# A change to a kernel

A Trainium2 kernel in raw Bass. Each change is traced through the code before it is run; then its result is given, and at the end why.

## The inputs

From the reference program:

~~~python
D_MODEL = 1024
BATCH = 1
SEQ = 128
DEPTH = 1
DEC_BATCH = 1
DEC_SEQ = 512
PAST_LEN = 128
GRID_W = 64
N_HEADS = 6
HEAD_DIM = 64
V_DIM = 2 * HEAD_DIM
ATTN_QK_WIDTH = N_HEADS * 2 * HEAD_DIM
ATTN_V_WIDTH = N_HEADS * V_DIM
N_FOURIER_GROUPS = 4
FOURIER_GROUP_DIM = 64
FOURIER_WIDTH = N_FOURIER_GROUPS * FOURIER_GROUP_DIM
IN_WIDTH = 2 * ATTN_QK_WIDTH + ATTN_V_WIDTH + FOURIER_WIDTH + 2 * D_MODEL
N_EXPERTS = 16
CAPACITY_FACTOR = 2
D_FF = 2816
ROPE_THETA = 10000.0
Q_BLOCK = 128
EPS = 1e-6
SUBLN_EPS = 1e-5
N_MOD = 6
kernel_name = 'hybrid_diffusion_diffattn_fnet_ec'
_drawn_inputs = setup_inputs
def setup_inputs(seed: int = 0) -> dict:
    key = jax.random.key(seed)
    ks = jax.random.split(key, 32)
    f32 = jnp.float32
    nrm = lambda k, shape, s: jax.random.normal(k, shape, f32) * s
    return {
        'x_prompt': nrm(ks[0], (BATCH, SEQ, D_MODEL), 1.0),
        'x_sample': nrm(ks[1], (DEC_BATCH, DEC_SEQ, D_MODEL), 1.0),
        'c': nrm(ks[2], (DEC_BATCH, D_MODEL), 1.0),
        'cache_k': nrm(ks[3], (DEC_BATCH, DEPTH, N_HEADS, PAST_LEN, 2 * HEAD_DIM), 1.0),
        'cache_v': nrm(ks[4], (DEC_BATCH, DEPTH, N_HEADS, PAST_LEN, V_DIM), 1.0),
        'c_ctx': nrm(ks[5], (D_MODEL,), 1.0),
        'w_mod': nrm(ks[6], (DEPTH, D_MODEL, N_MOD * D_MODEL), 0.5 * D_MODEL ** -0.5),
        'b_mod': nrm(ks[7], (DEPTH, N_MOD * D_MODEL), 0.02),
        'g_pre_mix': 1.0 + nrm(ks[8], (DEPTH, D_MODEL), 0.02),
        'g_post_mix': 1.0 + nrm(ks[9], (DEPTH, D_MODEL), 0.02),
        'g_pre_ffn': 1.0 + nrm(ks[10], (DEPTH, D_MODEL), 0.02),
        'g_post_ffn': 1.0 + nrm(ks[11], (DEPTH, D_MODEL), 0.02),
        'w_in': nrm(ks[12], (DEPTH, D_MODEL, IN_WIDTH), D_MODEL ** -0.5),
        'lam_q1': nrm(ks[13], (DEPTH, HEAD_DIM), 0.1),
        'lam_k1': nrm(ks[14], (DEPTH, HEAD_DIM), 0.1),
        'lam_q2': nrm(ks[15], (DEPTH, HEAD_DIM), 0.1),
        'lam_k2': nrm(ks[16], (DEPTH, HEAD_DIM), 0.1),
        'g_subln': 1.0 + nrm(ks[17], (DEPTH, V_DIM), 0.02),
        'w_proj_attn': nrm(ks[18], (DEPTH, ATTN_V_WIDTH, D_MODEL), ATTN_V_WIDTH ** -0.5),
        'w_proj_fourier': nrm(ks[19], (DEPTH, FOURIER_WIDTH, D_MODEL), FOURIER_WIDTH ** -0.5),
        'w_out': nrm(ks[20], (DEPTH, D_MODEL, D_MODEL), D_MODEL ** -0.5),
        'w_router': nrm(ks[21], (DEPTH, D_MODEL, N_EXPERTS), D_MODEL ** -0.5),
        'w_gate': nrm(ks[22], (DEPTH, N_EXPERTS, D_MODEL, D_FF), D_MODEL ** -0.5),
        'w_up': nrm(ks[23], (DEPTH, N_EXPERTS, D_MODEL, D_FF), D_MODEL ** -0.5),
        'w_down': nrm(ks[24], (DEPTH, N_EXPERTS, D_FF, D_MODEL), D_FF ** -0.5),
    }
def setup_inputs(seed=0):
    import zlib
    import numpy as np
    out = dict(_drawn_inputs(seed))
    spreads = {}
    factors = {'g_post_ffn': 8.0, 'lam_k1': 2.902, 'lam_k2': 2.874, 'g_subln': 3.295}
    for name, (base, spread) in spreads.items():
        noise = np.random.default_rng([zlib.crc32(name.encode()), seed]).standard_normal(out[name].shape)
        drawn = base * np.exp(spread * noise) if base else spread * noise
        out[name] = __import__('jax').numpy.asarray(drawn.astype(out[name].dtype))
    for name, factor in factors.items():
        out[name] = (out[name] * factor).astype(out[name].dtype)
    return out
~~~

## The kernel

This version passes the check below. Parts that the changes do not touch are left out, as marked.

~~~python
from contextlib import ExitStack
import math
import numpy as np
import concourse.bass as bass
from concourse import mybir
F32 = mybir.dt.float32
F32R = mybir.dt.float32r
U32 = mybir.dt.uint32
I32 = mybir.dt.int32
ALU = mybir.AluOpType
ACT = mybir.ActivationFunctionType
AXX = mybir.AxisListType.X
P = 128
D = 1024
KD = D // P
LAT = 512
CTX = 128
TOK = LAT + CTX
NT = TOK // P
NL = LAT // P
H = 6
DH = 64
# ... lines 23 to 29 left out
E_ = 16
# ... lines 31 to 35 left out
CL = 2 * LAT // E_
CC = 2 * CTX // E_
CT = CL + CC
NMOD = 6
NMB = 6
NB = (NMOD * D - NMB * 512) // P
NH = NB // 2
# ... lines 43 to 48 left out
CP = 96
# ... lines 50 to 52 left out
def constants():
    tok = np.arange(LAT)
    half = DH // 4
    fr = 10000.0 ** (-np.arange(half) / half)
    ang = np.stack([np.outer(tok // GRID_W, fr), np.outer(tok % GRID_W, fr)], 1)
    cos = np.repeat(np.cos(ang)[:, :, None, :], 2, 2)
    sin = np.stack([-np.sin(ang), np.sin(ang)], 2)
    rope = np.stack([cos.reshape(LAT, DH), sin.reshape(LAT, DH)], 1)
    def dft(n):
        a = 2 * np.pi * (np.outer(np.arange(n), np.arange(n)) % n) / n
        return np.cos(a), np.sin(a)
    def seq(n):
        c, s = dft(n)
        return np.stack([c, s], 1) / math.sqrt(n * FD)
    c, s = dft(FD)
    chan = np.concatenate([np.kron(np.eye(2), c), np.kron(np.eye(2), -s)], 1)
# ... lines 69 to 76 stand in the diff
        return np.asarray(v, dtype=np.float32).reshape(-1, P).T
    parts = [np.eye(P, dtype=np.float32)]
    parts += [col(i[n]) for n in ("b_mod", "g_pre_mix", "g_post_mix", "g_pre_ffn", "g_post_ffn", "c", "c_ctx", "g_subln")]
    return np.concatenate(parts, 1)
def lam_rows(i):
    lam = np.concatenate([np.asarray(i[n])[0] for n in ("lam_q1", "lam_k1", "lam_q2", "lam_k2")])
    return np.tile(lam, (P, 1))
def router_blocks(w_router):
    return np.asarray(w_router)[0].reshape(KD, P, E_).transpose(1, 0, 2).reshape(P, KD * E_)
# ... lines 86 to 117 left out
def modulation_rows(w_mod):
    rows = np.asarray(w_mod)[0][:, NMB * 512:].T.reshape(NH, 2, P, D).transpose(0, 2, 1, 3)
    return np.ascontiguousarray(rows).reshape(NH, P, 2 * D)
def condition_rows(i):
    rows = np.concatenate([np.asarray(i["c"]).reshape(-1), np.asarray(i["c_ctx"]).reshape(-1)])
    return np.tile(rows, (P, 1))
def program(nc, a, o):
# ... lines 125 to 127 left out
    with ExitStack() as ctx:
        def at(name, off, shape, dt=F32):
            return nc.alloc_sbuf_tensor_at(name, shape, dt, offset=SB0 + off)
        def sem(name):
            return ctx.enter_context(nc.semaphore(name))
        ps = ctx.enter_context(nc.psum_tensor("ps", [P, 8, 512], F32))
        xn_dram = nc.dram_tensor("xn_dram", [4 * TOK, 256], F32)
        ysum_dram = nc.dram_tensor("ysum_dram", [TOK, D], F32)
        x1_dram = nc.dram_tensor("x1_dram", [2 * TOK, 512], F32)
        gg_dram = nc.dram_tensor("gg_dram", [2 * KD, P], F32)
        RING = 135168
# ... lines 139 to 145 left out
        x1 = at("x1", RING, [P, NT, D])
# ... lines 147 to 217 left out
        xe = at("xe", E0, [P, 3, 256])
        xs = at("xs", E0 + 47104, [P, 3, 256])
        fG = at("fG", E0 + 11264, [E_, 3, 4, 32])
        yrA, yrB = at("yrA", E0 + 4096, [P, 512]), at("yrB", E0 + 6144, [P, 512])
        xeT = at("xeT", E0 + 8192, [P, KD, CP])
# ... lines 223 to 235 left out
        idx_r, idxR = at("idx_r", E0 + 52032, [CT, 1], I32), at("idxR", E0 + 52064, [CT, E_], I32)
        idx_sB = [at(f"idx_sB{n}", E0 + 51936 + 32 * n, [CC, 1], I32) for n in range(2)]
# ... lines 238 to 250 stand in the diff
            off = S0[0]
            S0[0] += (int(np.prod(shape[1:])) * 4 + 31) // 32 * 32
            return at(name, off, shape, dt)
        par = small("par", [P, 225])
        ident, pT = par[:, 0:P], par[:, P:P + 97]
        w_r = small("w_r", [P, KD, E_])
        modT = small("modT", [P, NMOD * KD, 2])
        A1, A2 = small("A1", [P, 2, KD]), small("A2", [P, 2, KD])
# ... lines 259 to 263 left out
        ss2, rs2 = small("ss2", [P, NT]), small("rs2", [P, NT])
# ... lines 265 to 268 left out
        idxT = small("idxT", [P, 3, E_], I32)
        idx_g = [small(f"idx_g{g}", [P, 1], I32) for g in range(3)]
        assert SB0 + S0[0] <= 229344, S0[0]
        G_PRE_MIX, G_POST_MIX, G_PRE_FFN, G_POST_FFN, C_COL = 48, 56, 64, 72, 80
        SH1, SC1, GT1, SH2, SC2, GT2 = (KD * i for i in range(NMOD))
# ... lines 274 to 305 left out
        y_done, y_used, x1_ready, x1_sq, x1_T = (
            sem(n) for n in ("y_done", "y_used", "x1_ready", "x1_sq", "x1_T"))
        h2_a, h2_v, lg_done, lneg_ready, lexp_ready, aff_ready, affT_done, affT_used = (
            sem(n) for n in ("h2_a", "h2_v", "lg_done", "lneg_ready", "lexp_ready", "aff_ready", "affT_done", "affT_used"))
        x2_stored = [sem(f"x2_stored{i}") for i in range(2)]
# ... lines 311 to 315 left out
        yb_low, yb_high = sem("yb_low"), sem("yb_high")
        w_ld = [sem(f"w_ld{i}") for i in range(RS)]
# ... lines 318 to 326 stand in the diff
        f_sq, f_ready, out_stored, prompt_stored = (sem(n) for n in ("f_sq", "f_ready", "out_stored", "prompt_stored"))
        ctx_summed, ld_f, ld_half = sem("ctx_summed"), sem("ld_f"), sem("ld_half")
# ... lines 329 to 335 left out
        x_mul, x_add = sem("x_mul"), sem("x_add")
        N_M1 = 4
        ROUND = [0, 2, 1, 3] + list(range(4, NMB))
        INP = [FW] + 6 * [HALF]
# ... lines 340 to 347 stand in the diff
            return slab[i] if i < 3 else slab_x if i == 3 else slab_y
        UNITS = [("f", 0, c, t) for t in (0, NL) for c in range(2)]
# ... lines 350 to 358 left out
        QK = [u for u, x in enumerate(UNITS) if x[0] in "qk"]
# ... lines 360 to 428 left out
        def home(t):
            return t if t == NL else NL - 1 - t
# ... lines 431 to 437 left out
        def val(e, per, c):
            return e[0] * per + (e[1] * per + c)
# ... lines 440 to 463 left out
        def weights(x):
# ... lines 465 to 467 left out
            m, half = pair_of[x]
# ... lines 469 to 497 left out
        def _(sp):
            sp.dma_start(par[:, :], a["small"]).then_inc(ld_par, 16)
            for t in TILES:
                src = a["x_prompt"][0] if t == NL else a["x_sample"][0, t * P:(t + 1) * P]
                sp.dma_start(x1[:, home(t), :], src).then_inc(ld_x[t], 16)
# ... lines 503 to 578 left out
            for t in LATE:
                src = a["x_prompt"][0] if t == NL else a["x_sample"][0, t * P:(t + 1) * P]
                sp.dma_start(x1[:, home(t), :], src).then_inc(ld_x[t], 16)
# ... lines 582 to 588 left out
            for n, pair in enumerate(PAIR_W):
                kind, e, G, k = pair[0]
                if n == 2:
                    sp.wait_ge(mg_ev, KD)
                    sp.dma_start(order[:, :], a["order"]).then_inc(ld_order, 16)
# ... lines 594 to 605 stand in the diff
                if n == 4 * PAIRS:
                    sp.wait_ge(gg_stored, 16)
                    rows = gg_dram[0:KD, :].rearrange("(o k) p -> o (k p)", o=1)
                    sp.dma_start(gg_l[:, :], rows.to_broadcast([P, D])).then_inc(gg_loaded, 16)
# ... lines 610 to 618 left out
                if n == RS - 1:
                    sp.wait_ge(y_used, NT)
# ... lines 621 to 633 left out
        def _(pool):
# ... lines 635 to 661 left out
            for g in range(NG):
                pool.wait_ge(o_mean, g + 1)
                n = len(GROUPS[g])
                link(pool.tensor_scalar(o_rs[:, g, 0:n], o_rs[:, g, 0:n], 1.0 / (2 * DH), SUB_EPS, ALU.mult, ALU.add))
                pool.tensor_tensor(o_rs[:, g, 0:n], o_rs[:, g, 0:n], mhalf[:, :].to_broadcast([P, n]),
                                   ALU.pow).then_inc(o_rstd, 1)
            def gather(g, done):
                rows = xn_dram[0:4 * LAT, :] if g < 2 else xn_dram[:, :]
                pool.indirect_dma_start(xe[:, g, :], None, rows,
                                        bass.IndirectOffsetOnAxis(ap=idx_g[g][:, :], axis=0)).then_inc(done, 16)
            def residual_stored(t):
# ... lines 673 to 678 stand in the diff
                rstd(rs2[:, i:i + 1], ss2[:, i:i + 1], D, EPS).then_inc(row_rs, 1)
                pool.wait_ge(xq_ready, i + 1)
                dst = xn_dram[4 * t * P:4 * (t + 1) * P, :].rearrange("(p x) d -> p (x d)", x=4)
                pool.dma_start(dst, xq[i % 2][:, :]).then_inc(x2_stored[i % 2], 16)
# ... lines 683 to 690 stand in the diff
            def scatter():
                pool.indirect_dma_start(ysum_dram[:, :], bass.IndirectOffsetOnAxis(ap=idx_r[:, :], axis=0), yr[0:CT, :], None,
                                        compute_op=ALU.add).then_inc(scattered, 16)
# ... lines 694 to 700 stand in the diff
            first_rows(1)
            pool.wait_ge(tab_set, 1)
            pool.wait_ge(gg_set, 1)
            pool.dma_start(gg_dram[:, :], ggT[:, :]).then_inc(gg_stored, 16)
            with pool.Fori(0, E_ - 2) as e:
                pool.wait_ge(xs_ready, e + 2)
# ... lines 707 to 713 stand in the diff
                pool.wait_ge(scattered, e * 16 + NT * 16)
                pool.sem_inc(pool_turn, 1)
# ... lines 716 to 769 left out
        def _(pe):
            def mm(out, lhsT, rhs, first, last, **kw):
                return pe.matmul(out, lhsT, rhs, start=first, stop=last, **kw)
# ... lines 773 to 949 left out
            def gate_piece(n):
                m, j, x, k = PIECES[n]
                half, s = 6 * m + 2 * j + x, 2 * m + j
# ... lines 953 to 1016 left out
            def out_proj(i, s0, s1):
                t = LATE[i]
                if s0 == 0:
                    if i == 0:
                        pe.wait_ge(gg_ev, 4)
                        pe.wait_ge(mg_ev, KD - 1)
                    if i >= 2:
                        pe.wait_ge(y_used, i if t == NL else i - 1)
                for s in range(s0, s1):
                    n, k = divmod(s, KD)
                    if i == 0 and n == 0:
                        pe.wait_ge(m_lo, k + 1)
                        pe.wait_ge(wo_lo_ready, k + 1)
                    out = ps[:, y_bank(i) + n, :]
                    hi, lo = mT_hi[:, t, k, :], mT_lo[:, k, t * P:(t + 1) * P]
                    mm(out, hi, wo_hi[:, k, n * 512:(n + 1) * 512], k == 0, False)
                    mm(out, lo, wo_hi[:, k, n * 512:(n + 1) * 512], False, False)
                    last = mm(out, hi, wo_lo[:, k, n * 512:(n + 1) * 512], False, k == KD - 1)
                if s1 == 2 * KD:
                    last.then_inc(y_done, 1)
# ... lines 1037 to 1045 left out
            def router(i):
                pe.wait_ge(h2_a, i + 1)
                pe.wait_ge(h2_v, i + 1)
                if i >= 1:
                    pe.wait_ge(lneg_ready, i)
                for k in range(KD):
                    last = mm(ps[:, 6, 0:E_], h2T[i % 2][:, k, :], w_g[:, cond(LATE[i]), k, :], k == 0, k == KD - 1)
                last.then_inc(lg_done, 1)
            def aff_T(i):
# ... lines 1055 to 1059 left out
                pe.transpose(dst, aff[i % 2][:, :], ident).then_inc(affT_done, 1)
            out_proj(0, 0, 16)
            out_proj(1, 0, 8)
            x1_T_(0)
            pe.wait_ge(wr_ready, 1)
            mm(ps[:, 6, 64:64 + 2 * E_], one[:, :].to_broadcast([P, P]),
               s_part[:, :, :].rearrange("p c e -> p (c e)"), True, True).then_inc(shift_done, 1)
            out_proj(1, 8, 16)
            out_proj(2, 0, 8)
            x1_T_(1)
            out_proj(2, 8, 10)
            router(0)
            out_proj(2, 10, 16)
            out_proj(3, 0, 8)
# ... lines 1074 to 1098 stand in the diff
            x1_T_(3)
            a0_rows(0)
            a0_rows(1)
            out_proj(4, 0, 2)
            aff_T(1)
            a0_rows(2)
            router(3)
            out_proj(4, 2, 5)
# ... lines 1107 to 1117 stand in the diff
            def tables_T():
                pe.transpose(ps[0:2 * KD, 4, 256:256 + P], GG2[:, :, :].rearrange("p c k -> p (c k)"), ident)
# ... lines 1120 to 1129 left out
            def gate_up(e, G):
                n = 2 * GW[G]
                for k in range(KD):
                    if k == 0 and G == 0:
                        pe.wait_ge(x_add, val(e, 2, 3))
                    if k == 0 and G == 2:
                        pe.wait_ge(hid_ready, val(e, NGRP, 1))
                    elif k == 0 and not is_first(e):
                        pe.wait_ge(hid_ready, val(e, NGRP, 0 if G == 0 else -1))
# ... lines 1139 to 1144 left out
            def down(e, G):
                pe.wait_ge(hidT_ready, val(e, NGRP, G + 1))
                if G == 0 and not is_first(e):
                    pe.wait_ge(yr_ready, val(e, 2, 0))
# ... lines 1149 to 1174 left out
            def first_part(G, ks, groups):
                n = 2 * GW[G]
                for k in ks:
                    w = arrived(("gu", 0, G, k))
                    for g in groups:
                        for x in range(4):
                            last = mm(ps[32 * x:32 * x + 32, group_bank(G) + g, 0:n], xeT[:, k, 32 * g:32 * g + 32],
                                      w[:, x * n:(x + 1) * n], k == 0, k == KD - 1)
                    if 2 in groups:
                        last.then_inc(w_used, 1)
            def context_rows():
                pe.wait_ge(tab_ready, 1)
                rows_T(3, 2).then_inc(tabT_done, 1)
# ... lines 1188 to 1214 stand in the diff
                    first_gate_up()
                else:
# ... lines 1217 to 1225 left out
        def _(act):
# ... lines 1227 to 1230 left out
            for t in TILES:
                act.wait_ge(ld_x[t], 16)
                act.activation(xn[:, t, :], x1[:, home(t), :], ACT.Square, accum_out=ssx[:, t:t + 1]).then_inc(row_sq, 1)
            def mod_copy(i):
# ... lines 1235 to 1238 left out
                act.activation(mrow[:, :], ps[:, 6 + i % 2, :], ACT.Copy).then_inc(mrow_ready, 1)
            def x_raw(k):
                act.wait_ge(xT_lat, k + 1)
                act.activation(hT[:, k, 0:LAT], ps[:, k % 4, :], ACT.Copy).then_inc(h_odd, 1)
# ... lines 1243 to 1248 left out
            for b in range(2):
                act.wait_ge(xT_ctx, b + 1)
                act.activation(hT[:, 4 * b:4 * b + 4, LAT:TOK], ps[:, b, :].rearrange("p (k t) -> p k t", k=4),
                               ACT.Copy).then_inc(h_odd, 1)
            def modulated(k, c, c0, c1):
                return act.activation(hT[:, k, c0:c1], hT[:, k, c0:c1], ACT.Identity, bias=modT[:, SH1 + k, c:c + 1],
                                      scale=A1[:, c, k:k + 1])
# ... lines 1256 to 1265 left out
            def in_high(n, piece):
# ... lines 1267 to 1272 left out
                act.activation(in_hi[n % 2][:, k:k + 2, :], in_slab[n % 2][:, k:k + 2, :], ACT.Copy).then_inc(high_ready, 1)
            def fourier_out(u):
                c0, c1 = (0, LAT) if u < 2 else (LAT, TOK)
                act.wait_ge(z_done, u + 1)
                act.activation(fT[:, u % 2, c0:c1], ps[:, bank(u), 0:c1 - c0], ACT.Copy).then_inc(z_act, 1)
            act.wait_ge(h_even, 9)
            act.wait_ge(h_odd, 11)
            for t in range(NT):
# ... lines 1281 to 1286 left out
                act.activation(hT_hi[:, :, t * P:(t + 1) * P], hT[:, :, t * P:(t + 1) * P], ACT.Copy).then_inc(hh_ready, 1)
# ... lines 1288 to 1295 left out
            def t_copy(j):
                act.wait_ge(t_done, j + 1)
                b = ps[:, 4 + j % 2, 0:HALF].rearrange("p (h t) -> p h t", h=3)
                kind, _, half, t = UNITS[QK[j]]
                h0 = 3 * half
                if kind == "q":
                    act.activation(qT[:, h0:h0 + 3, t * P:(t + 1) * P], b, ACT.Copy, scale=DH ** -0.5).then_inc(t_ev, 1)
                else:
                    act.activation(kT[:, h0:h0 + 3, P + t * P:2 * P + t * P], b, ACT.Copy).then_inc(t_ev, 1)
            for u, (kind, n, half, t) in enumerate(UNITS):
                if kind == "v" or kind != "f" and t == NL:
                    act.wait_ge(z_done, u + 1)
                if kind == "v":
                    act.activation(vr[:, t + 1, half * HALF:(half + 1) * HALF], ps[:, bank(u), 0:HALF],
                                   ACT.Copy).then_inc(z_act, 1)
# ... lines 1311 to 1382 left out
            def half_tanh(n):
# ... lines 1384 to 1391 left out
                act.activation(buf[:, x * HT:(x + 1) * HT], ps[:, 5 + n % 3, 0:HT], ACT.Tanh, scale=0.5).then_inc(sig_done, 1)
# ... lines 1393 to 1413 left out
            for h in range(H):
                act.activation(oT_hi[:, h, :], oT[:, h, :], ACT.Copy).then_inc(high_ready, 1)
# ... lines 1416 to 1418 left out
            def scale_rows():
# ... lines 1420 to 1422 left out
                for b in range(4):
                    act.activation(ggrow[:, b // 2, (b % 2) * 512:(b % 2 + 1) * 512], ps[:, 4 + b, :],
                                   ACT.Copy).then_inc(gg_ev, 1)
            def merged_high(m):
                act.wait_ge(mg_ev, m + 1)
                act.wait_ge(gate_done, 6 * KD)
                act.activation(mT_hi[:, :, m, :], mT[:, m, :].rearrange("p (t c) -> p t c", c=P), ACT.Copy).then_inc(m_hi, 1)
            def out_high(k):
                act.wait_ge(ld_wo, 16)
                act.activation(wo_hi[:, k, :], wo_sb[:, k, :], ACT.Copy).then_inc(wo_hi_ready, 1)
# ... lines 1433 to 1441 left out
            def y_square(i):
                act.wait_ge(y_done, i + 1)
# ... lines 1444 to 1450 left out
            def quarters(i):
                act.wait_ge(row_rs, residual_rs(i))
                if i >= 2:
                    act.wait_ge(x2_stored[i % 2], 16 * (i // 2))
                dst = xq[i % 2][:, :].rearrange("p (x f c) -> p f x c", x=4, f=KD)
                src = x1[:, home(LATE[i]), :].rearrange("p (f x c) -> p f x c", f=KD, x=4)
                act.activation(dst, src, ACT.Copy, scale=rs2[:, i:i + 1]).then_inc(xq_ready, 1)
            def h2_high(i):
# ... lines 1459 to 1461 left out
                act.activation(h2T[i % 2][:, 4:KD, :], ps[:, 5, :].rearrange("p (k t) -> p k t", k=4), ACT.Copy).then_inc(h2_a, 1)
            def l_exp(i):
                act.wait_ge(lneg_ready, i + 1)
                if i >= 2:
                    act.wait_ge(affT_done, i - 1)
                    act.wait_ge(a0_ready, i - 1)
# ... lines 1468 to 1478 left out
            x1_square(3)
            l_exp(2)
# ... lines 1481 to 1495 stand in the diff
            quarters(4)
            l_exp(4)
            def silu(e, G):
                act.wait_ge(w_used, used_up("gu", e, G))
                if G > 0 or not is_first(e):
                    act.wait_ge(hid_ready, val(e, NGRP, G))
                b = group_bank(G)
                act.activation(sil[:, :, 0:GW[G]], ps[:, b:b + 3, 0:GW[G]], ACT.Silu).then_inc(sil_ready, 1)
            def result_out(e):
                act.wait_ge(w_used, used_up("d", e, 2))
                act.wait_ge(scattered, val(e, 16, 16 * NT))
                for n in range(2):
                    last = act.activation(yr[0:CL, 512 * n:512 * n + 512], ps[CL * n:CL * n + CL, 3, :], ACT.Copy,
                                          scale=gA[CL * n:CL * n + CL, bass.ds(number(e), 1)])
                last.then_inc(yr_ready, 1)
                for n in range(2):
                    last = act.activation(yr[CL:CT, 512 * n:512 * n + 512], ps[32 * n:32 * n + CC, 4, :], ACT.Copy,
                                          scale=gB[32 * n:32 * n + CC, bass.ds(number(e), 1)])
# ... lines 1514 to 1540 left out
            rows = gg_dram[KD:2 * KD, :].rearrange("(o k) p -> o (k p)", o=1)
            act.dma_start(gg_c[:, :], rows.to_broadcast([P, D])).then_inc(gg_loaded, 16)
# ... lines 1543 to 1549 left out
            act.activation(yb[0:64, :], ps[64:128, 4, :], ACT.Copy).then_inc(yb_low, 1)
# ... lines 1551 to 1555 left out
            act.activation(f_dump[:, 0:512], yrA[:, :], ACT.Square, scale=D ** -0.5, accum_out=ssz[:, 0:1]).then_inc(f_sq, 1)
        @block.vector
        def _(dve):
# ... lines 1559 to 1563 left out
            for t in TILES:
                dve.wait_ge(row_rs, TILES.index(t) + 1)
                dve.tensor_scalar(xn[:, t, :], x1[:, home(t), :], rsx[:, t:t + 1], None, ALU.mult).then_inc(xn_ready, 1)
# ... lines 1567 to 1571 left out
            def mod_sum(i):
# ... lines 1573 to 1575 left out
                dve.tensor_reduce(modT[:, m:m + 4, :], parts[:, :, 0:2, :], AXX, ALU.add).then_inc(mod_summed, 1)
# ... lines 1577 to 1639 left out
            def rotate(j, u):
                kind, n, half, t = UNITS[u]
# ... lines 1642 to 1794 left out
            for m in range(KD):
# ... lines 1796 to 1804 left out
                dve.tensor_tensor(mT[:, m, :], mT[:, m, :], t_pa[:, :], ALU.add).then_inc(mg_ev, 1)
# ... lines 1806 to 1825 left out
            def residual(i):
# ... lines 1827 to 1832 left out
                dve.scalar_tensor_tensor(row[i % 2][:, :], ps[:, b:b + 2, :].rearrange("p b n -> p (b n)"),
                                         rsy[:, i:i + 1], ggrow[:, cond(t), :], ALU.mult, ALU.mult).then_inc(y_used, 1)
                dve.wait_ge(y_used, i + 1)
                dve.tensor_tensor(x1[:, home(t), :], x1[:, home(t), :], row[i % 2][:, :], ALU.add).then_inc(x1_ready, 1)
# ... lines 1837 to 1847 left out
            def affinity(i):
# ... lines 1849 to 1852 left out
                if i < NL:
                    dve.wait_ge(aff_ready, i + 1)
                    dve.tensor_copy(a0[:, i:i + 1], aff[i % 2][:, 0:1]).then_inc(a0_ready, 1)
            def choose(work, n, c0, r, more):
                v8, i8 = topv[:, c0 + 8 * r:c0 + 8 * r + 8], topi[:, c0 + 8 * r:c0 + 8 * r + 8]
                link(dve.max(v8, work[:, 0:n]))
                link(dve.max_index(i8, v8, work[:, 0:n]))
                if more:
                    link(dve.match_replace(work[:, 0:n], v8, work[:, 0:n], -1.0))
# ... lines 1862 to 1873 left out
            def compare(t, n0, n1, slot, op, within=None):
# ... lines 1875 to 1880 left out
                else:
                    done = dve.scalar_tensor_tensor(out, there, a0[:, t:t + 1], within, op, ALU.mult,
# ... lines 1883 to 1889 left out
            link(dve.memset(counts5[:, :, :], 0.0))
            dve.wait_ge(ld_order, 16)
            dve.wait_ge(a0_spread, 2)
            compare(0, 0, 2, 0, ALU.is_gt)
            compare(0, 0, 1, 3, ALU.is_equal, earlier)
# ... lines 1895 to 1900 stand in the diff
            compare(1, 2, 3, 1, ALU.is_gt)
            compare(2, 0, 2, 4, ALU.is_ge)
            compare(2, 2, 3, 1, ALU.is_gt)
            compare(2, 2, 3, 3, ALU.is_equal, earlier)
            affinity(3)
            dve.wait_ge(a0_spread, 4)
            for t in range(NL):
                compare(t, 3, 4, 2, ALU.is_gt)
            compare(3, 0, 2, 4, ALU.is_ge)
            compare(3, 2, 3, 0, ALU.is_ge)
# ... lines 1911 to 1923 stand in the diff
                dve.tensor_tensor(dst, src, gain_, ALU.mult).then_inc(x_mul, 1)
            def shifted(c, g0, g1):
# ... lines 1926 to 1954 stand in the diff
            link(dve.tensor_copy(work_c[:, :], ps[0:E_, 7, P:2 * P]))
            for r in range(CC // 8):
                choose(work_c, CTX, CL, r, r < CC // 8 - 1)
            for x in range(4):
                for n in range(2):
                    last = dve.tensor_scalar(fG[:, 2, x, CC * n:CC * (n + 1)], topi[:, CL:CT], 4.0, float(4 * LAT + x),
                                             ALU.mult, ALU.add)
            link(last)
            dve.sem_inc(tab_ready, 1)
# ... lines 1964 to 1970 stand in the diff
                    last = dve.tensor_scalar(fG[:, g, x, :], topi[:, 32 * g:32 * g + 32], 4.0, float(x), ALU.mult, ALU.add)
# ... lines 1972 to 1979 stand in the diff
            for n in range(2):
                dve.tensor_scalar(fA[:, n * CL:(n + 1) * CL], topf[:, 0:CL], 2.0, float(n), ALU.mult, ALU.add)
                dve.tensor_scalar(fB[:, n, :], topf[:, CL:CT], 2.0, float(n), ALU.mult, ALU.add)
                dve.tensor_copy(vA[:, n * CL:(n + 1) * CL], topv[:, 0:CL])
            for n in range(4):
                last = dve.tensor_copy(vB[:, 32 * n:32 * n + CC], topv[:, CL:CT])
# ... lines 1986 to 1990 left out
            for n in range(2):
                dve.tensor_scalar(idx_oB[n][:, :], ps[0:CC, 4, (5 + n) * E_ - 1:(5 + n) * E_], -2.0 * LAT, None, ALU.add)
            dve.tensor_copy(ggT[:, :], ps[0:2 * KD, 4, 256:256 + P]).then_inc(gg_set, 1)
            dve.tensor_copy(gA[:, :], ps[:, 4, 2 * E_:3 * E_])
            dve.tensor_copy(idxR[:, :], ps[0:CT, 4, 6 * E_:7 * E_])
# ... lines 1996 to 2009 stand in the diff
                dve.wait_ge(sil_ready, val(e, NGRP, G + 1))
                if G > 0 or not is_first(e):
                    dve.wait_ge(hidT_ready, val(e, NGRP, G))
                n, b = GW[G], group_bank(G)
                dve.tensor_tensor(hid[:, :, 0:n], sil[:, :, 0:n], ps[:, b:b + 3, n:2 * n], ALU.mult).then_inc(hid_ready, 1)
            def turned(e, G):
                dve.wait_ge(hid_ready, val(e, NGRP, G + 1))
                dve.transpose(hidT[G][:, :, :], hid[:, :, 0:GW[G]]).then_inc(hidT_ready, 1)
            def result_sum(e):
                dve.wait_ge(w_used, used_up("d", e, 2))
                dve.tensor_copy(yb[CL:CT, :], ps[CL + 32:CT + 32, 4, :]).then_inc(yb_high, 1)
                dve.wait_ge(yb_high, val(e, 1, 1))
                dve.wait_ge(yb_low, val(e, 1, 1))
                scale = gB[CL:CT, bass.ds(number(e), 1)]
                dve.scalar_tensor_tensor(yr[CL:CT, 0:512], ps[CL:CT, 4, :], scale, yr[CL:CT, 0:512], ALU.mult, ALU.add)
                dve.scalar_tensor_tensor(yr[CL:CT, 512:D], yb[CL:CT, :], scale, yr[CL:CT, 512:D],
                                         ALU.mult, ALU.add).then_inc(yr_ready, 1)
# ... lines 2027 to 2041 left out
            def finish(i):
# ... lines 2043 to 2047 left out
                dve.tensor_tensor(fin[t][:, :], fin[t][:, :], x1[:, home(t), :], ALU.add).then_inc(f_ready, 1)
# ... lines 2049 to 2070 left out
            def both_halves(i, n, m):
# ... lines 2072 to 2074 left out
                dve.scalar_tensor_tensor(rsz[0:2 * m, n:n + 1], ssz[0:2 * m, n:n + 1], EPS, ssw[0:2 * m, n:n + 1],
                                         ALU.add, ALU.add).then_inc(z_sum, 1)
            def finished(i, n, p, z, zg, zx):
                dve.wait_ge(f_rs, NT + i + 1)
                dve.scalar_tensor_tensor(z[0:p, :], zg[0:p, :], rsz[0:p, n:n + 1], zx[0:p, :], ALU.mult,
                                         ALU.add).then_inc(f_ready, 1)
            dve.wait_ge(ctx_summed, 1)
            dve.scalar_tensor_tensor(yrB[0:64, :], ps[0:64, 4, :], gB[0:64, e:e + 1], zfB[:, :], ALU.mult,
                                     ALU.add).then_inc(z_ready, 1)
            dve.wait_ge(z_ready, 1)
            dve.wait_ge(yb_low, E_)
            dve.scalar_tensor_tensor(yrB[0:64, :], yb[0:64, :], gB[0:64, e:e + 1], yrB[0:64, :], ALU.mult, ALU.add).then_inc(z_ready, 1)
# ... lines 2087 to 2091 left out
            dve.scalar_tensor_tensor(yrA[:, :], ps[:, 3, :], gA[:, e:e + 1], zfA[:, :], ALU.mult, ALU.add).then_inc(z_ready, 1)
# ... lines 2093 to 2129 left out
~~~

## The check

Each version is built for the chip and then run in the instruction-level simulator with its race detector on. The run must end, and the outputs must be finite and agree with the reference within bounds. A version can fail by a data race, a semaphore race, a deadlock, NaN or inf, wrong values, a read of memory that it has not written, or a refusal by the build. The simulator fills memory that was never written with NaN and refuses most reads of bytes that still belong to an earlier tile.

## Change 1, to the kernel above

~~~diff
--- before.py
+++ after.py
@@ -69,8 +69,11 @@
     rope = rope.reshape(NL, P, 2 * DH).transpose(1, 0, 2)
     long = seq(LAT)
     half = np.concatenate([long[:, 0, 0:HC], long[:, 1, 0:HS]], 1).reshape(NL, P, HC + HS).transpose(1, 0, 2)
-    earlier = np.arange(P)[None, :] < np.arange(P)[:, None]
-    order = np.concatenate([np.tile(np.arange(CL), (P, 1)), earlier], 1)
+    p = np.arange(P)
+    earlier = p[None, :] < p[:, None]
+    rows = np.stack([np.stack([4 * p, np.full(P, 4 * P * t)], 1) for t in range(NL)] + [np.tile([1, 0], (P, 1))], 1)
+    quarter = np.where(p[:, None] == 0, p[None, :] // 32, 0)
+    order = np.concatenate([np.tile(np.arange(CL), (P, 1)), earlier, rows.reshape(P, -1), quarter], 1)
     return {"rope": rope, "dftl": half, "dftc": seq(CTX), "chan": chan, "order": order}
 def small_columns(i):
     def col(v):
@@ -238,13 +241,15 @@
         work = at("work", 131072, [E_, LAT])
         topv = at("topv", 133120, [E_, CT])
         topi = at("topi", 133440, [E_, CT], U32)
-        order = at("order", 106496, [P, CL + P])
+        NR = 2 * (NL + 1)
+        order = at("order", 106496, [P, CL + P + NR + P])
         places, earlier = order[:, 0:CL], order[:, CL:CL + P]
-        a0, rank = at("a0", 107264, [P, NL]), at("rank", 107296, [P, NL])
-        counts5 = at("counts5", 107328, [P, NL, 5])
-        onehot = at("onehot", 107424, [P, NL, CL])
-        chosen = at("chosen", 108448, [P, 512])
-        compared = at("compared", 108448, [P, 20 * P], mybir.dt.bfloat16)
+        a0, rank = at("a0", 107840, [P, NL]), at("rank", 107872, [P, NL])
+        counts5 = at("counts5", 107904, [P, NL, 5])
+        onehot = at("onehot", 108000, [P, NL, CL], mybir.dt.bfloat16)
+        row_numbers = at("row_numbers", 108512, [P, NR + P], mybir.dt.bfloat16)
+        compared = at("compared", 108800, [P, 20 * P], mybir.dt.bfloat16)
+        xs_first = at("xs_first", 108800, [P, 2, 256])
         topf = at("topf", E0 + 49792, [E_, CT])
         S0 = [E0 + 53248]
         def small(name, shape, dt=F32):
@@ -318,9 +323,9 @@
         w_last_ld = [sem(f"w_last_ld{i}") for i in range(len(LAST_AT))]
         idxg_set, idxs_set, gathered, scattered = (
             sem(n) for n in ("idxg_set", "idxs_set", "gathered", "scattered"))
-        ld_order, a0_ready, a0_spread, counted, onehot_ready = (
-            sem(n) for n in ("ld_order", "a0_ready", "a0_spread", "counted", "onehot_ready"))
-        first_chosen, chosen_copied, first_T = sem("first_chosen"), sem("chosen_copied"), sem("first_T")
+        first_gathered, first_turned = sem("first_gathered"), sem("first_turned")
+        ld_order, a0_ready, a0_spread, counted, onehot_ready, first_places = (
+            sem(n) for n in ("ld_order", "a0_ready", "a0_spread", "counted", "onehot_ready", "first_places"))
         pool_turn = sem("pool_turn")
         xs_ready, sil_ready, hid_ready, yr_ready = (
             sem(n) for n in ("xs_ready", "sil_ready", "hid_ready", "yr_ready"))
@@ -340,8 +345,8 @@
         N_SPLIT = 4 * 6
         FLOW = [("mod", i) for i in range(N_M1)]
         FLOW += [("in", 0), ("in", 1), ("mod", 4), ("half", 0), ("half", 1), ("in", 2), ("mod", 5), ("in", 3), ("half", 2),
-                 ("half", 3), ("in", 4), ("half", 4), ("half", 5), ("in", 5), ("half", 6), ("in", 6)]
-        FLOW += [("half", h) for h in range(7, NH)]
+                 ("half", 3), ("in", 4), ("half", 4), ("half", 5), ("in", 5), ("half", 6), ("half", 7), ("in", 6)]
+        FLOW += [("half", h) for h in range(8, NH)]
         def slab_of(kind, i):
             if kind == "in":
                 return f_slab if i == 0 else in_slab[i % 2]
@@ -594,12 +599,13 @@
                     sp.wait_ge(y_done, 4)
                 if n == 3:
                     sp.wait_ge(y_done, NT)
+                    sp.wait_ge(first_gathered, 32)
                 if n == 6:
                     sp.wait_ge(x2_stored[1], 16 * (NT // 2))
                     sp.wait_ge(x1_sq, NL)
                     sp.wait_ge(lg_done, NL)
                 if n == RS - 1:
-                    sp.wait_ge(first_T, 1)
+                    sp.wait_ge(x_add, 2)
                     sp.wait_ge(x1_sq, NT)
                     sp.wait_ge(x2_stored[0], 16 * ((NT + 1) // 2))
                     sp.wait_ge(lexp_ready, NT)
@@ -673,6 +679,12 @@
                 dst = x1_dram[2 * t * P:2 * (t + 1) * P, :].rearrange("(p n) d -> p (n d)", n=2)
                 pool.dma_start(dst, x1[:, home(t), :]).then_inc(x1_stored, 16)
             for i, t in enumerate(LATE):
+                if t == NL:
+                    for x in range(2):
+                        pool.wait_ge(x2_stored[x], 32)
+                    pool.wait_ge(idxg_set, 2)
+                    gather(0, first_gathered)
+                    gather(1, first_gathered)
                 pool.wait_ge(row_sq, NT + i + 1)
                 rstd(rsy[:, i:i + 1], ssy[:, i:i + 1], D, EPS).then_inc(row_rs, 1)
                 pool.wait_ge(x1_sq, i + 1)
@@ -683,8 +695,7 @@
                 if t < NL:
                     residual_stored(t)
             pool.wait_ge(x2_stored[0], 16 * ((NT + 1) // 2))
-            pool.wait_ge(x2_stored[1], 16 * (NT // 2))
-            pool.wait_ge(idxg_set, 1)
+            pool.wait_ge(idxg_set, 3)
             gather(2, gathered)
             residual_stored(NL)
             pool.wait_ge(tab_set, 1)
@@ -694,7 +705,7 @@
             def first_rows(e):
                 for g in range(3):
                     pool.tensor_copy(idx_g[g][:, :], idxT[:, g, e:e + 1]).then_inc(idxg_set, 1)
-                pool.wait_ge(idxg_set, 3 * e + 1)
+                pool.wait_ge(idxg_set, 3 * e + 3)
                 for g in range(3):
                     gather(g, gathered)
             pool.wait_ge(xs_ready, 1)
@@ -707,7 +718,7 @@
                 pool.sem_inc(pool_turn, 1)
                 for g in range(3):
                     pool.tensor_copy(idx_g[g][:, :], idxT[:, g, bass.ds(e + 2, 1)]).then_inc(idxg_set, 1)
-                pool.wait_ge(idxg_set, e * 3 + 7)
+                pool.wait_ge(idxg_set, e * 3 + 9)
                 pool.sem_inc(pool_turn, 1)
                 for g in range(3):
                     gather(g, gathered)
@@ -1074,25 +1085,21 @@
             x1_T_(2)
             out_proj(3, 8, 16)
             def a0_rows(t):
+                if t == 0:
+                    pe.wait_ge(y_used, NL)
                 if t == 3:
                     pe.wait_ge(h2_a, NL)
-                if t == 0:
-                    pe.wait_ge(y_used, NL)
                 pe.wait_ge(a0_ready, t + 1)
                 pe.transpose(a0_row(t), a0[:, t:t + 1].to_broadcast([P, P]), ident).then_inc(a0_spread, 1)
-            def choose_first():
+            def first_rows_of():
                 pe.wait_ge(onehot_ready, 1)
-                for t in range(NL):
-                    for x in range(4):
-                        half, g = divmod(x, 2)
-                        last = mm(ps[32 * x:32 * x + 32, 1, :], onehot[:, t, 32 * g:32 * g + 32],
-                                  x1[:, home(t), 512 * half:512 * half + 512], t == 0, t == NL - 1)
-                last.then_inc(first_chosen, 1)
-            def first_turn():
-                pe.wait_ge(chosen_copied, 1)
-                for c in range(4):
-                    last = pe.transpose(ps[:, 2 - c // 2 * 2, c % 2 * P:(c % 2 + 1) * P], chosen[:, c * P:(c + 1) * P], ident)
-                last.then_inc(first_T, 1)
+                for g in range(2):
+                    for t in range(NL + 1):
+                        for x in range(4):
+                            chosen = onehot[:, t, 32 * g:32 * g + 32] if t < NL else row_numbers[:, NR + 32 * x:NR + 32 * x + 32]
+                            last = mm(ps[32 * x:32 * x + 32, 1, 2 * g:2 * g + 2], chosen, row_numbers[:, 2 * t:2 * t + 2],
+                                      t == 0, t == NL)
+                last.then_inc(first_places, 1)
             router(1)
             aff_T(0)
             router(2)
@@ -1107,11 +1114,9 @@
             aff_T(2)
             a0_rows(3)
             aff_T(3)
-            out_proj(4, 5, 8)
-            choose_first()
-            out_proj(4, 8, 11)
-            first_turn()
-            out_proj(4, 11, 16)
+            out_proj(4, 5, 10)
+            first_rows_of()
+            out_proj(4, 10, 16)
             def rows_T(bank_, g):
                 return pe.transpose(ps[:, bank_, g * E_:(g + 1) * E_], fG[:, g, :, :].rearrange("e x j -> e (x j)"),
                                     par[0:E_, 0:E_])
@@ -1188,27 +1193,29 @@
             def latent_rows():
                 pe.wait_ge(tab_ready, 2)
                 for g in range(2):
-                    last = rows_T(7, g)
+                    last = rows_T(3, g)
                 last.then_inc(tabT_done, 1)
             def first_gate_up():
+                pe.wait_ge(x_add, 1)
+                first_part(0, range(2), (0,))
                 pe.wait_ge(x_add, 2)
-                first_part(0, range(3), (0, 1))
+                first_part(0, range(2), (1,))
                 x1_T_(NT - 1)
+                first_part(0, range(2, 3), (0, 1))
+                router(NT - 1)
                 first_part(0, range(3, 4), (0, 1))
-                router(NT - 1)
-                first_part(0, range(4, 5), (0, 1))
                 aff_T(NT - 1)
-                first_part(0, range(5, 7), (0, 1))
+                first_part(0, range(4, 6), (0, 1))
                 context_rows()
-                first_part(0, range(7, KD), (0, 1))
-                first_part(1, range(3), (0, 1))
-                latent_rows()
-                first_part(1, range(3, 4), (0, 1))
+                first_part(0, range(6, KD), (0, 1))
+                first_part(1, range(5), (0, 1))
                 pe.wait_ge(x_add, 3)
                 first_part(0, range(KD), (2,))
+                for k in range(KD):
+                    first_part(1, (k,), (2,) if k < 5 else (0, 1, 2))
+                    if k == 4:
+                        latent_rows()
                 tables_T()
-                for k in range(KD):
-                    first_part(1, (k,), (2,) if k < 4 else (0, 1, 2))
                 pe.wait_ge(tab_set, 1)
             def multiply_expert(e):
                 if is_first(e):
@@ -1481,15 +1488,6 @@
             h2_high(3)
             quarters(3)
             l_exp(3)
-            act.wait_ge(first_chosen, 1)
-            act.activation(chosen[:, :], ps[:, 1, :], ACT.Copy).then_inc(chosen_copied, 1)
-            act.wait_ge(first_T, 1)
-            for c in range(2):
-                for half in range(2):
-                    k, n = 4 * half + 2 + c, c * P + CL * half
-                    last = act.activation(xeT[:, k, 0:CL], ps[:, 0, n:n + CL], ACT.Identity,
-                                          bias=modT[:, SH2 + k, 0:1], scale=A2[:, 0, k:k + 1])
-            last.then_inc(x_add, 1)
             y_square(4)
             x1_square(4)
             h2_high(4)
@@ -1895,6 +1893,7 @@
             compare(1, 0, 1, 4, ALU.is_ge)
             compare(1, 1, 2, 0, ALU.is_gt)
             compare(1, 1, 2, 3, ALU.is_equal, earlier)
+            dve.tensor_copy(row_numbers[:, :], order[:, CL + P:CL + P + NR + P])
             l_max(3)
             dve.wait_ge(a0_spread, 3)
             compare(0, 2, 3, 1, ALU.is_gt)
@@ -1911,13 +1910,16 @@
             link(compare(3, 3, 4, 3, ALU.is_equal, earlier))
             dve.tensor_reduce(rank[:, :], counts5[:, :, :], AXX, ALU.add).then_inc(counted, 1)
             dve.wait_ge(counted, 1)
-            for t in range(NL):
-                last = dve.tensor_scalar(onehot[:, t, :], places, rank[:, t:t + 1], rs2[:, t:t + 1], ALU.is_equal, ALU.mult)
-            last.then_inc(onehot_ready, 1)
+            dve.tensor_tensor(onehot[:, :, :], places.unsqueeze(1).to_broadcast([P, NL, CL]),
+                              rank[:, :].unsqueeze(2).to_broadcast([P, NL, CL]), ALU.is_equal).then_inc(onehot_ready, 1)
+            dve.wait_ge(first_places, 1)
+            for g in range(2):
+                dve.tensor_scalar(idx_g[g][:, :], ps[:, 1, 2 * g:2 * g + 1], ps[:, 1, 2 * g + 1:2 * g + 2], None,
+                                  ALU.add).then_inc(idxg_set, 1)
             dve.wait_ge(affT_done, NL)
             dve.tensor_copy(work[:, :], ps[0:E_, 7, :]).then_inc(affT_used, 1)
             dve.wait_ge(affT_used, 1)
-            def scaled(c, g0, g1):
+            def scaled(c, g0, g1, xs=xs):
                 src = xs[:, g0:g1, :].rearrange("p g (f j) -> p f g j", f=KD)
                 dst = xeT[:, :, 32 * g0:32 * g1].rearrange("p f (g j) -> p f g j", j=32)
                 gain_ = A2[:, c, :].unsqueeze(2).unsqueeze(3).to_broadcast([P, KD, g1 - g0, 32])
@@ -1926,29 +1928,28 @@
                 dst = xeT[:, :, 32 * g0:32 * g1]
                 shift = modT[:, SH2:SH2 + KD, c:c + 1].to_broadcast([P, KD, 32 * (g1 - g0)])
                 dve.tensor_tensor(dst, dst, shift, ALU.add).then_inc(x_add, 1)
-            def first_latents():
-                dve.wait_ge(first_T, 1)
-                for c in range(2):
-                    for half in range(2):
-                        k, n = 4 * half + c, c * P + CL * half
-                        last = dve.tensor_scalar(xeT[:, k, 0:CL], ps[:, 2, n:n + CL], A2[:, 0, k:k + 1],
-                                                 modT[:, SH2 + k, 0:1], ALU.mult, ALU.add)
-                last.then_inc(x_add, 1)
+            def first_latents(g):
+                dve.wait_ge(first_gathered, 32 if g else 16)
+                dve.transpose(xs_first[:, g, :], xe[:, g, :]).then_inc(first_turned, 1)
+                dve.wait_ge(first_turned, g + 1)
+                if g == 0:
+                    dve.wait_ge(y_done, NT)
+                scaled(0, g, g + 1, xs_first)
+                dve.wait_ge(x_mul, g + 1)
+                shifted(0, g, g + 1)
             def first_context():
                 dve.wait_ge(gathered, 16)
                 dve.transpose(xs[:, 2, :], xe[:, 2, :]).then_inc(xs_ready, 1)
                 dve.wait_ge(xs_ready, 1)
                 scaled(1, 2, 3)
-                dve.wait_ge(x_mul, 1)
+                dve.wait_ge(x_mul, 3)
                 shifted(1, 2, 3)
-            for r in range(3):
-                choose(work, LAT, 0, r, True)
-            first_latents()
-            for r in range(3, 5):
-                choose(work, LAT, 0, r, True)
+            choose(work, LAT, 0, 0, True)
+            for g in range(2):
+                first_latents(g)
             residual(NT - 1)
             h2_low(NT - 1)
-            choose(work, LAT, 0, 5, True)
+            choose(work, LAT, 0, 1, True)
             l_max(NT - 1)
             affinity(NT - 1)
             dve.wait_ge(affT_done, NT)
@@ -1964,7 +1965,10 @@
             dve.wait_ge(tabT_done, 1)
             dve.tensor_copy(idx_g[2][:, :], ps[:, 3, 2 * E_:2 * E_ + 1]).then_inc(idxg_set, 1)
             dve.tensor_copy(idxT[:, 2, :], ps[:, 3, 2 * E_:3 * E_])
-            for r in range(6, CL // 8):
+            for r in range(2, 5):
+                choose(work, LAT, 0, r, True)
+            first_context()
+            for r in range(5, CL // 8):
                 choose(work, LAT, 0, r, r < CL // 8 - 1)
             for g in range(2):
                 for x in range(4):
@@ -1972,8 +1976,7 @@
             link(last)
             dve.sem_inc(tab_ready, 1)
             dve.wait_ge(tabT_done, 2)
-            dve.tensor_copy(idxT[:, 0:2, :], ps[:, 7, 0:2 * E_].rearrange("p (g e) -> p g e", g=2))
-            first_context()
+            dve.tensor_copy(idxT[:, 0:2, :], ps[:, 3, 0:2 * E_].rearrange("p (g e) -> p g e", g=2))
             dve.tensor_copy(topf[:, 0:CL], topi[:, 0:CL])
             link(dve.tensor_scalar(topf[:, CL:CT], topi[:, CL:CT], float(LAT), None, ALU.add))
             link(dve.memset(vB[:, :], 0.0))
@@ -1996,14 +1999,14 @@
             dve.tensor_copy(gB[:, :], ps[:, 4, 3 * E_:4 * E_]).then_inc(tab_set, 1)
             def tokens_scaled(e):
                 dve.wait_ge(gathered, val(e, 48, 16))
-                dve.wait_ge(x_mul, val(e, 2, -1))
+                dve.wait_ge(x_mul, val(e, 2, 1))
                 dve.transpose(xs[:, :, :].rearrange("p g d -> p (g d)"), xe[:, :, :].rearrange("p g d -> p (g d)")).then_inc(
                     xs_ready, 1)
                 dve.wait_ge(xs_ready, val(e, 1, 1))
                 scaled(0, 0, 2)
                 scaled(1, 2, 3)
             def tokens_shifted(e):
-                dve.wait_ge(x_mul, val(e, 2, 1))
+                dve.wait_ge(x_mul, val(e, 2, 3))
                 shifted(0, 0, 2)
                 shifted(1, 2, 3)
             def gated(e, G):
~~~

### Trace

1. The hunks in order.
- `constants`: `order` gains `rows` (10 columns) and `quarter` (128).
- Layout: `order` widens to 330 columns. `a0`, `rank`, `counts5`, `onehot` (now bf16) and `compared` move. `row_numbers` and `xs_first` are new, `chosen` is gone.
- Semaphores: `first_gathered`, `first_turned`, `first_places` replace `first_chosen`, `chosen_copied`, `first_T`.
- `FLOW`: half 7 moves before in 6.
- SP: weight pair 3 also waits `first_gathered` 32. Pair RS-1 waits `x_add` 2 instead of `first_T`.
- Pool: gathers 0 and 1 are issued before tile NL, and the `idxg_set` thresholds change.
- PE: `first_rows_of` writes bank 1, `latent_rows` moves to bank 3, and `first_gate_up` is reordered.
- ACT: the copy of `chosen` and its half of `xeT` are removed.
- DVE: new `row_numbers`, `onehot`, `idx_g` and `first_latents(g)`. The `choose` rounds are redistributed and the `x_mul` counts shift.

2. Bytes of the moved tiles. `order` is 330*4 = 1320, so 106496..107816. `a0` runs 107840..107856, `rank` 107872..107888, `counts5` 107904..107984. `onehot` is 4*64*2 = 512, so 108000..108512. `row_numbers` is 138*2 = 276, ending at 108788. `compared` runs 108800..113920 and `xs_first` 108800..110848. The only overlap is `xs_first` with `compared`. `link(compare(3, 3, 4, 3, ...))`, the reduction and the `counted` wait precede it on the same engine. Neighbours above 113568 are not printed.

3. Are the row numbers right? The table gives 4p and 512t, at most 508 and 1536, both exact in bf16. For `t == NL` the stationary operand holds x only in row 0 and the moving operand is [1, 0], adding x to the first column. The output at partition 32x+j is (4p + x, 512t), and the sum is row 4*(128t+p)+x of `xn_dram`. This matches the store with "(p x) d". The operands agree in dtype, both bf16.

4. Do the accumulation groups clear each other in bank 1? For each g, the four x values are four different quadrants. Group g=0 ends at t = NL before g=1 starts. A later `first_mm` clears bits but not data, so columns 0:2 survive. The sum in `tensor_scalar` has one tensor input and one pointer scalar from PSUM. By the Trainium skill's PSUM page pointer scalars do not count toward the one-PSUM-input limit.

5. `idxg_set`: DVE raises it to 2, then to 3 with `idx_g[2]`. Pool waits 2 and 3. `first_rows(1)` raises it to 6 and waits 3*1+3 = 6. Loop trip e=0 raises it to 9 and waits 9; trip e=1 raises it to 12 and waits 12; the last trip, e=13, reaches and waits 48. The counts agree.

6. Is `xn_dram` ready? LATE[4] is the context tile, as its use in `out_proj` suggests. Before it, `x2_stored[0]` at 32 covers i=0,2 and `x2_stored[1]` at 32 covers i=1,3. These are all outstanding stores on each semaphore, so both thresholds are full totals.

7. Is `xe[:, 0, :]` ready when DVE reads it? Pool runs:
`gather(0, first_gathered)`
`gather(1, first_gathered)`
Nothing is awaited between them. Each is an indirect DMA with `.then_inc(done, 16)`, so both are in flight on one semaphore. DVE runs `dve.wait_ge(first_gathered, 32 if g else 16)`. For g=0 that is 16, followed by `dve.transpose(xs_first[:, g, :], xe[:, g, :])`.

8. Does 16 mean that gather 0 landed? The Trainium skill's DMA page says up to 16 engines finish independently, each posting its own +1, and that two DMAs in flight sharing a semaphore can fill a threshold between them. Twelve increments of gather 0 with four of gather 1 give 16, while part of `xe[:, 0, :]` is missing. Being issued from one queue does not repair this: completion is not ordered across the 16 engines.

9. Does another wait close it before the transpose? DVE's preceding waits are `first_places`, `affT_done`/`affT_used` and those of `link` in `choose`, all independent of the gathers. `dve.wait_ge(y_done, NT)` comes after the transpose and concerns PE. SP's wait for 32 orders a weight load and what SP issues after it, not DVE's read. Nothing closes it for g=0. For g=1 the wait is 32, the full total.

10. Do the other gather waits have this shape? `first_context` waits `gathered` 16 when only gather 2 is out, since `first_rows(1)` follows `xs_ready` 1. `tokens_scaled` for e=1 waits 48+16 = 64, all four gathers. The new 16-of-32 threshold is different from these.

11. Counts on DVE and PE. `x_add` runs 1, 2, then 3 with the context. Expert 1 waits 5 in `gate_up`. `x_mul` runs 1, 2, 3; expert 1 waits 2+1 = 3, raises it to 5 and waits 2+3 = 5. In G=0, groups 0 and 1 cover k 0..7 once. In G=1 they cover k 0..4 and then 5..7. `choose` covers rounds 0, 1, 2..4, 5..7.

12. Could bank 3 collide? `latent_rows` waits `tab_ready` 2, raised after DVE's copy of `idxT[:, 2, :]` from bank 3. DVE reads the new columns after `tabT_done` 2 and before `tab_set`, which PE awaits before leaving `first_gate_up`. Ordered.

13. Is there a cycle? Pool at tile NL needs `idxg_set` 2, which needs `first_places` after `out_proj(4, 5, 10)`. That needs nothing from Pool's tile NL. DVE's `first_latents` then needs the gathers and `y_done` NT, both reachable. Pair RS-1's `x_add` 2 is reachable before G=1's last rows. The slab waits behind the `FLOW` swap are left out, as are earlier tenants of `xe[:, 0:2, :]`; neither can be judged.

14. Weighing: arithmetic, layout and counts hold where printed. The fault is the threshold of 16 on `first_gathered` with two unordered gathers incrementing it. It exists on every schedule in which gather 1 is issued before gather 0 completes, and no line prevents that. The forecast is a report of a semaphore race on that wait; the same fault could also be seen as a data race on `xe[:, 0, :]`.

Verdict before the run: it fails with a semaphore race (chance of passing: 14 in 100).

### Result

The version failed with a semaphore race.

~~~text
SemaphoreRace: DVE (I-14062) waits for semaphore $220 first_gathered >= 16, which can be met by Pool (I-1119) (incremented it to 16) and also by Pool (I-1122) (incremented it to 32): on hardware the wait may pass after either.
~~~

## Trying a fix

Steps 7 to 9 found this fault. The reported wait is DVE's `first_gathered >= 16`; Pool I-1119 and I-1122 are the two gathers that raise $220 to 16 and 32. A repair must order gather 1's increments after gather 0's completion; one Pool wait does so and needs no further semaphore.

~~~diff
--- before.py
+++ after.py
@@ -685,4 +685,5 @@
                     pool.wait_ge(idxg_set, 2)
                     gather(0, first_gathered)
+                    pool.wait_ge(first_gathered, 16)
                     gather(1, first_gathered)
                 pool.wait_ge(row_sq, NT + i + 1)
~~~

Gather 1 is issued only after all 16 increments of gather 0, so a count of 16 can only mean that gather 0 landed, and the uncounted increments follow the counted ones. SP and DVE still reach 32. The new wait needs nothing but gather 0, so it closes no cycle, and no semaphore or byte is added. The remaining risk is a hidden second fault, likely in the earlier tenants of `xe[:, 0:2, :]` or the slab waits, which are not printed. Chance of passing: 77 in 100.

The patched version passed the check.

The run confirms the cure in the simulator; the patched version was not run on a chip. `first_gathered` is new in change 1, so the diff shows every increment of it, and I-1119 and I-1122 are the two gathers. The patch adds more order than needed: gather 1 is not issued until gather 0 has landed, so the overlap of the two transfers is given up. DVE may still turn group 0 while gather 1 runs. The sentence above that a repair must order gather 1's increments after gather 0's completion is too strict. A semaphore of its own for gather 1, with the waits of DVE and SP changed to match, or a DVE wait for 32 at g=0 as well, would also remove the fault and leave both transfers in flight together.

## Why change 1 failed

The rule comes from the message and from the Trainium skill's DMA page: for DMAs that share a semaphore, a wait for part of their total is sound only if increments outside it follow those it counts, or follow the wait itself. Two gathers in flight give neither order.

Before the change these rows came from matmuls on `x1`, with no gather. The wait for 16 on `gathered` had one gather out.

By that page a chip could be harmed too: the transpose could read stale parts of `xe[:, 0, :]`. Chip not run.

The trace in hindsight. The verdict before the run was right. Steps 7 and 8 decided it, and step 9 showed that no earlier DVE wait covers the g=0 read.

Recounted: `idxg_set` goes 2, 3, 6, 9 and ends at 48 for e=13. `order` is 1320 bytes and ends at 107816. Expert 1 waits for `gathered` 64. The `choose` rounds come to 8.

The patched version keeps the row numbers, the bank 1 groups, the moved tiles and the `FLOW` swap. Its pass therefore also settles, in the simulator and with the added wait in place, the doubts of step 13 on the slab waits and the earlier tenants of `xe`, which rested on left-out lines.

To carry over. When a change issues several DMAs back to back on one semaphore and a consumer waits for less than their full total, check whether a later DMA's increments can fill that threshold. If they can, there are several kinds of repair. The consumer can wait for the full total, or each transfer consumed separately can have its own semaphore. Or the later DMA can be ordered after the earlier one's full count or after the consumer's wait, which gives up the overlap of the two transfers.
